# A change to a kernel

A Trainium2 kernel in raw Bass. Each change is traced through the code before it is run; then its result is given, and at the end why.

## The inputs

From the reference program:

~~~python
D_MODEL = 1024
BATCH = 1
SEQ = 1024
DEPTH = 1
DEC_BATCH = 8
DEC_SEQ = 16
PAST_LEN = 512
CHUNK = 64
N_META = 16
EPS = 1e-6
POOL_GROUPS = 4
POOL_WINDOWS = (2, 4, 8, 16)
POOL_GROUP_DIM = D_MODEL // POOL_GROUPS
POOL_WIDTH = POOL_GROUPS * POOL_GROUP_DIM
POOL_STATE = max(POOL_WINDOWS) - 1
N_HEADS = 8
N_KV_HEADS = 2
HEAD_DIM = D_MODEL // N_HEADS
KV_REP = N_HEADS // N_KV_HEADS
Q_WIDTH = N_HEADS * HEAD_DIM
KV_WIDTH = N_KV_HEADS * HEAD_DIM
N_IDX_HEADS = 4
IDX_DIM = 64
IDX_TOPK = 256
IDX_W_SCALE = (N_IDX_HEADS * IDX_DIM) ** -0.5
ATTN_SCALE = HEAD_DIM ** -0.5
QUERY_BLOCK = 128
ROPE_THETA = 500000.0
ROT_FRACTION = 4
IN_WIDTHS = (POOL_WIDTH, Q_WIDTH, KV_WIDTH, KV_WIDTH, N_IDX_HEADS * IDX_DIM, IDX_DIM, N_IDX_HEADS, D_MODEL, D_MODEL)
SPLIT_POINTS = tuple(int(s) for s in np.cumsum(IN_WIDTHS)[:-1])
IN_WIDTH = sum(IN_WIDTHS)
N_EXPERT_GROUPS = 4
EXPERTS_PER_GROUP = 8
N_EXPERTS = N_EXPERT_GROUPS * EXPERTS_PER_GROUP
EXPERT_TOPK = 2
def setup_inputs(seed: int = 0) -> dict:
    key = jax.random.key(seed)
    ks = jax.random.split(key, 22)
    def nrm(k, shape, scale=1.0):
        return jax.random.normal(k, shape, jnp.float32) * scale
    return {
        'x_prompt': nrm(ks[0], (BATCH, SEQ, D_MODEL)),
        'x_sample': nrm(ks[1], (DEC_BATCH, DEC_SEQ, D_MODEL)),
        'cache_k': nrm(ks[2], (DEPTH, DEC_BATCH, N_META + PAST_LEN, N_KV_HEADS, HEAD_DIM)),
        'cache_v': nrm(ks[3], (DEPTH, DEC_BATCH, N_META + PAST_LEN, N_KV_HEADS, HEAD_DIM)),
        'cache_idx_k': nrm(ks[4], (DEPTH, DEC_BATCH, N_META + PAST_LEN, IDX_DIM)),
        'state_pool': nrm(ks[5], (DEPTH, DEC_BATCH, POOL_STATE, POOL_WIDTH)),
        'meta_tokens': nrm(ks[6], (N_META, D_MODEL)),
        'norm_mix_g': 1.0 + nrm(ks[7], (DEPTH, D_MODEL), 0.01),
        'norm_ffn_g': 1.0 + nrm(ks[8], (DEPTH, D_MODEL), 0.01),
        'norm_final_g': 1.0 + nrm(ks[9], (D_MODEL,), 0.01),
        'w_in': nrm(ks[10], (DEPTH, D_MODEL, IN_WIDTH), D_MODEL ** -0.5),
        'w_pool': nrm(ks[11], (DEPTH, POOL_GROUPS, POOL_GROUP_DIM, POOL_GROUP_DIM), POOL_GROUP_DIM ** -0.5),
        'pool_scale': 1.0 + nrm(ks[12], (DEPTH, POOL_WIDTH), 0.01),
        'w_attn_out': nrm(ks[13], (DEPTH, Q_WIDTH, D_MODEL), Q_WIDTH ** -0.5),
        'w_out': nrm(ks[14], (DEPTH, D_MODEL, D_MODEL), D_MODEL ** -0.5),
        'w_router_group': nrm(ks[15], (DEPTH, D_MODEL, N_EXPERT_GROUPS), D_MODEL ** -0.5),
        'b_router_group': nrm(ks[16], (DEPTH, N_EXPERT_GROUPS), 0.01),
        'w_router_expert': nrm(ks[17], (DEPTH, D_MODEL, N_EXPERTS), D_MODEL ** -0.5),
        'b_router_expert': nrm(ks[18], (DEPTH, N_EXPERTS), 0.01),
        'w_expert_gate': nrm(ks[19], (DEPTH, N_EXPERTS, D_MODEL, D_EXPERT), D_MODEL ** -0.5),
        'w_expert_up': nrm(ks[20], (DEPTH, N_EXPERTS, D_MODEL, D_EXPERT), D_MODEL ** -0.5),
        'w_expert_down': nrm(ks[21], (DEPTH, N_EXPERTS, D_EXPERT, D_MODEL), D_EXPERT ** -0.5),
    }
def setup_inputs(seed=0):
    import zlib
    import numpy as np
    out = dict(_drawn_inputs(seed))
    spreads = {}
    factors = {}
    for name, (base, spread) in spreads.items():
        noise = np.random.default_rng([zlib.crc32(name.encode()), seed]).standard_normal(out[name].shape)
        drawn = base * np.exp(spread * noise) if base else spread * noise
        out[name] = jnp.asarray(drawn.astype(out[name].dtype))
    for name, factor in factors.items():
        out[name] = (out[name] * factor).astype(out[name].dtype)
    return out
~~~

## The kernel

This version passes the check below. Parts that the changes do not touch are left out, as marked.

~~~python
import math
from contextlib import ExitStack
import numpy as np
import concourse.bass as bass
from concourse import mybir
F32 = mybir.dt.float32
F32R = mybir.dt.float32r
BF16 = mybir.dt.bfloat16
I32 = mybir.dt.int32
U32 = mybir.dt.uint32
ALU = mybir.AluOpType
ACT = mybir.ActivationFunctionType
AX = mybir.AxisListType
P = 128
# ... lines 15 to 18 left out
DEC_B, DEC_S = 8, 16
PAST = 512
CHUNK = 64
# ... lines 22 to 27 left out
HEADS, KVH, HD, REP = 8, 2, 128, 4
IH, ID = 4, 64
TOPK_P = 256
TOPK_S = (PAST + DEC_S) // 4
CACHE = META + PAST
SK = CACHE + DEC_S
ATTN_SCALE = HD ** -0.5
# ... lines 35 to 43 left out
MASKED = -3.0e38
# ... lines 45 to 56 left out
def build(nc, a):
    ctx = ExitStack()
    with ctx:
# ... lines 60 to 92 left out
        with ExitStack() as key_rest:
            key_rest.enter_context(nc.sbuf_tensor("values_first", [P, 2560], F32))
            k_lo = key_rest.enter_context(nc.sbuf_tensor("keys_lo", [P, KVH, COLS], F32R))
# ... lines 96 to 100 left out
        with ExitStack() as heads_lo_s:
            heads_lo_s.enter_context(nc.sbuf_tensor("sample_stats", [P, 16], F32))
            o_lo_s = heads_lo_s.enter_context(nc.sbuf_tensor("o_lo_sample", [P, HEADS, TOK - SEQ], F32R))
# ... lines 104 to 109 left out
        nbuf_t = sb("nbuf", [P, 1536])
        small = sb("small", [P, 510])
        small_i = sb("small_i", [P, NT * 2 + 3 * NE + 2 + 3], I32)
        sbias = sb("sbias", [P, SK], BF16)
# ... lines 114 to 121 left out
        with ExitStack() as query_parts:
            query_parts.enter_context(nc.sbuf_tensor("sample_first", [P, 7760], F32))
            k_hi = query_parts.enter_context(nc.sbuf_tensor("keys_hi", [P, KVH, SAMPLE0], F32R))
            q_hi = [query_parts.enter_context(nc.sbuf_tensor(f"queries_hi{q}", [P, REP, P], F32R)) for q in range(2)]
# ... lines 126 to 143 left out
        with ExitStack() as heads_lo_p:
            o_lo_p = heads_lo_p.enter_context(nc.sbuf_tensor("o_lo_prompt", [P, HEADS, SEQ], F32R))
# ... lines 146 to 154 left out
        with ExitStack() as first_group:
            first_group.enter_context(nc.sbuf_tensor("first_probs", [P, 1040], F32))
            q_hi_first = first_group.enter_context(nc.sbuf_tensor("first_queries_hi", [P, REP, P], F32R))
# ... lines 158 to 171 left out
        def sm(*dims):
            off = sm_at[0]
            sm_at[0] += int(np.prod(dims))
            assert sm_at[0] <= 510
            return view(small, off, *dims)
        cbf = cbf_raw[:, :].bitcast(BF16)
        ident = consts[:, K_ID:K_ID + P]
# ... lines 179 to 204 left out
        assert sm_at[0] <= 510
# ... lines 206 to 219 left out
        over_row = nbuf_t[:, 1504:1536].bitcast(I32)
# ... lines 221 to 236 left out
        kiC = view(RQ, 3088 + 2560, 4, SK)
        idxd = view(RQ, 7824, IH, 2, ID)
        NREL = 4
        rel = nbuf_t[:, :].rearrange("p (a b) -> p a b", a=NREL)
        vS = view(RK, 0, 10, 256)
        kT = view(RK, 2560, KVH, COLS)
        n_keys = [META + P * (i + 1) for i in range(NPT)]
        s_off = [4896 + sum(n_keys[:i]) for i in range(NPT)]
        sc = [RK[:, s_off[i]:s_off[i] + n_keys[i]] for i in range(NPT)]
        s_off_s = s_off[-1] + n_keys[-1]
        assert s_off_s + SK + 4 <= 10240
        sc_s = RK[:, s_off_s:s_off_s + SK + 4]
        qT = view(RQ, 0, HEADS, TOK)
        zT = view(RQ, 0, 2, COLS)
        wa = view(RQ, 2336, SAMPLE0)
        dT = view(RQ, 3376, 2, TOK)
        sg = view(RQ, 5680, 2, TOK)
        za, zb = view(RS, 0, DEC_B, 31), view(RS, 248, DEC_B, 31)
        nbuf = nbuf_t[:, :].rearrange("p (a b) -> p a b", a=6)
        nflat = nbuf_t[:, :]
        wpool = nflat[:, 0:1024].rearrange("p (g k d) -> p g k d", g=2, k=2)
        zs = nflat[:, 1024:1520].rearrange("p (a b c) -> p a b c", a=2, b=DEC_B)
        PB = [view(RT, 1520, REP, 1040), view(RT, 5680, REP, 1040)]
        PB_FIRST = [RW[:, 4096 + 1040 * r:4096 + 1040 * (r + 1)] for r in range(3)] + [RW[:, 0:1040]]
# ... lines 261 to 266 stand in the diff
        qsb = view(RH, 7376, 3, HEADS * DEC_S)
        wao_raw = [RK[:, 7168 - 3072 * q:7168 - 3072 * q + D].rearrange("p (k n) -> p k n", k=KD) for q in range(3)]
        mT = view(RH, 0, NT, KD, P)
        wout = view(RT, 0, KD, D)
        sB = view(RT, 8192, 2, TOK)
        mtmp = view(RT, 10496, 2, 384)
        x2 = view(RK, 0, NT, D)
        gffn = RK[:, 9216:10240]
        h2 = view(RT, 8192, 2, D)
# ... lines 276 to 296 left out
        def rtile(*dims, dt=None):
# ... lines 298 to 300 left out
            assert r_at[0] <= 1040
# ... lines 302 to 338 left out
        bank = [ctx.enter_context(nc.psum_tensor(f"bank{i}", [P, 512], F32)) for i in range(8)]
# ... lines 340 to 355 left out
        W_AT = [sum(W_STEPS[:n]) for n in range(NPC + 1)]
# ... lines 357 to 360 left out
        for n, (kind, b, c0, wd) in enumerate(PIECES):
# ... lines 362 to 371 left out
        RI = {key: i for i, key in enumerate(ROPED)}
        N_IDX = 18
        N_K = 28
        LOW_AT = {key: n for n, key in enumerate(key for key in ROPED[0:N_IDX] if key[2] < 9)}
# ... lines 376 to 383 left out
        V_FIRST = META + CHUNK
# ... lines 385 to 389 left out
        def key_tile(x, j):
            if j == trs_of(x) - 1:
                return n_keys[x[1]] - CHUNK, CHUNK
# ... lines 393 to 397 left out
        def first_tile(key):
            kind, b, tt = key
            if tt != TILES[kind][0]:
                return None
            return [n for n, pc in enumerate(PIECES) if pc[0:2] == (kind, b)][0]
        SCU = [(i, c, h) for i in range(1, NPT) for c in splits(n_keys[i], 384) for h in range(IH)]
        SCU += [(8, c, h) for c in splits(SK) for h in range(IH)]
        SC_PER_V = 9
        assert SC_PER_V * (10 - V_HEAD) >= len(SCU)
        PG = [("p", i, g) for i in reversed(range(NPT)) for g in range(KVH)]
        NPG = len(PG)
        NG_ALL = NPG + DEC_B
# ... lines 410 to 419 stand in the diff
            return splits(n_keys[x[1]]) if x[0] == "p" else splits(SK)
        def trs_of(x):
            return x[1] + 2 if x[0] == "p" else 2
# ... lines 423 to 429 stand in the diff
            return [1, 2 * len(KEY_CHUNKS) + 2][n] if n < 2 else 3 * len(KEY_CHUNKS) + n + 1
        def rest_at(n):
            return 1 if n == 0 else len(KEY_CHUNKS) + n + 1
        def q_at(x):
            n = PG.index(x)
            return q_hi[n % 2] if n else q_hi_first, (slice(REP * x[2], REP * x[2] + REP), slice(x[1] * P, (x[1] + 1) * P)), n
        def slot_of(x):
            return (PG.index(x) if x[0] == "p" else x[1]) % 2
        def before(x):
            if x[0] == "p":
                n = PG.index(x)
                return PG[n - 2] if n >= 2 else None
            return ("s", x[1] - 2, 0) if x[1] >= 2 else None
# ... lines 443 to 449 left out
        def stat(x, r, kind):
            if x[0] == "p":
                q = 4 * slot_of(x) + r
                return {"least3": mx3[:, q, :], "least": mx1[:, q:q + 1] if len(chunks_of(x)) > 1 else mx3[:, q, 0:1],
                        "sum": rsum[:, q:q + 1], "inv": rinv[:, q:q + 1]}[kind]
            q = 8 * slot_of(x)
            o, w = {"least3": (0, 3), "least": (3, 1), "sum": (5, 1), "inv": (6, 1)}[kind]
            return RS[:, q + o:q + o + w]
        def plan(st):
            nb = trs_of(PG[st]) if st >= 0 else 0
            todo = [(r, m) for r in range(REP) for m in range(len(chunks_of(PG[st + 1])))] if st + 1 < NPG else []
# ... lines 461 to 502 left out
        dve_c = sem("dve_chain")
# ... lines 504 to 519 left out
        a_exp = sem("exp_done")
        a_p = sem("probs_ready")
        a_t = sem("probs_transposed")
        a_te = sem("probs_transposed_evacuated")
        a_o = sem("head_output_done")
        a_oe = sem("head_output_evacuated")
# ... lines 526 to 591 left out
        def _(sp):
# ... lines 593 to 642 left out
            def cache_in(b):
                if b >= 3:
                    sp.wait_ge(a_o, O_AT["s", b - 3, 0] + 1)
# ... lines 646 to 668 left out
            sp.wait_ge(a_oe, NG_ALL)
# ... lines 670 to 741 left out
        def _(pe):
# ... lines 743 to 755 left out
            def h_trans(tt):
                rows = tcols(tt)[1]
                pe.wait_ge(hn_ready, tt + 1)
                for hf in range(2):
                    if tt >= 2:
                        pe.wait_ge(h_ready, 2 * tt - 1 + hf)
                    for q in range(4):
                        k = 4 * hf + q
                        last = nc.tensor.transpose(h_bank(tt, hf)[:, q * P:q * P + rows],
                                                   xin[tt % NX][0:rows, k * P:(k + 1) * P], ident[0:rows, 0:rows])
# ... lines 766 to 781 left out
            def proj_nat(key):
                kind, b, tt = key
                n = [i for i, pc in enumerate(PIECES) if pc[0:2] == (kind, b)][0]
# ... lines 785 to 790 left out
            def trans(key):
# ... lines 792 to 804 left out
                src = nbuf[0:rows, r % 6, :]
                idn = ident[0:rows, 0:rows]
                if kind == "ki":
                    last = nc.tensor.transpose(bk[:, 0:rows], src[:, 0:P], idn)
                elif kind == "qi" and tt == 9:
# ... lines 810 to 812 left out
                else:
                    for j in range(2):
                        last = nc.tensor.transpose(bk[:, j * P:j * P + rows], src[:, j * P:(j + 1) * P], idn)
# ... lines 816 to 859 left out
            def pool_prod(g):
                pe.wait_ge(win_done, 2 * g + 2)
                pe.wait_ge(wp_in[g % 2], 16 * (g // 2 + 1))
                for cc in range(2):
                    for j, (c0, c1) in enumerate(TOK3):
# ... lines 865 to 869 left out
            for n, (kind, b, _, _) in enumerate(PIECES):
# ... lines 871 to 873 left out
                for cc in range(2):
                    for j, (c0, c1) in enumerate(COL3 if kind == "z" else TOK3):
# ... lines 876 to 883 left out
            def qk(x, r, m):
# ... lines 885 to 890 left out
                elif n >= 3:
                    pe.wait_ge(a_sm, n - 2)
                b = logits_bank(x, n)
                if kind == "p":
                    qh, (_, ts_), nq = q_at(x)
                    out, lo = b[:, 0:c1 - c0], o_hi[:, REP * g + r, ts_]
                    if r == 0 and m == 0:
                        pe.wait_ge(qk_high, high_at(nq))
                    if nq < KVH and r == 0:
# ... lines 900 to 905 left out
                    if nq < KVH and r == 0:
                        pe.wait_ge(*((qk_low, m + 2) if nq == 0 else (k_low1, m + 1)))
                    last = mm(out, qh[:, r, :], k_lo[:, g, c0:c1], start=False, stop=True)
                else:
# ... lines 910 to 912 left out
                    kt = kTb[:, i % 3, :].rearrange("p (g n) -> p g n", g=KVH)
                    mm(b[:, 0:c1 - c0], repb[:, i, :], sbias[:, c0:c1], start=True, stop=False,
                       skip_group_check=True)
                    for gg in range(KVH):
                        q_b = qsb[:, i % 3, 64 * gg:64 * gg + 64]
                        last = mm(b[64 * gg:64 * gg + 64, 0:c1 - c0], q_b, kt[:, gg, c0:c1],
                                  start=False, stop=True, skip_group_check=True)
                last.then_inc(a_s, 1)
            def p_trans(x, j):
                t = T_AT[x] + j
                if t >= 2:
                    pe.wait_ge(a_te, t - 1)
                k0, rows = key_tile(x, j)
                for r in range(REP):
                    last = nc.tensor.transpose(bank[3 + t % 2][0:rows, r * P:(r + 1) * P],
                                               probs_of(x, r)[:, k0:k0 + rows], ident)
                last.then_inc(a_t, 1)
            def p_values(x, j):
                g = x[2]
                nb = trs_of(x)
# ... lines 933 to 939 stand in the diff
                       start=False, stop=True, skip_group_check=True).then_inc(a_o, 1)
                else:
                    rows = key_tile(x, j)[1]
                    mm(out[:, :], values[0:rows, :], PT[0:rows, t % 3, :], start=(j == 0), stop=False, skip_group_check=True)
# ... lines 944 to 950 stand in the diff
                    last.then_inc(a_t, 1)
                else:
                    pe.wait_ge(a_te, t)
                    nc.tensor.transpose(bank[3 + (t + 1) % 2][0:32, 0:P], pb[:, 512:SK], ident).then_inc(a_t, 1)
# ... lines 955 to 970 stand in the diff
            pe.wait_ge(selected, NT)
# ... lines 972 to 980 stand in the diff
                        qk(PG[st + 1], r, m)
                for r, m in after:
                    qk(PG[st + 1], r, m)
                pe.wait_ge(zero_ready, 3)
                for j in range(max(nb - 2, 0), nb):
                    if st - 1 in S_STEP:
                        s_trans(S_STEP[st - 1], j - (nb - 2))
                    p_values(PG[st], j)
                if st - 1 in S_STEP:
                    s_values(S_STEP[st - 1])
                if st in S_STEP:
                    for m in range(len(chunks_of(S_STEP[st]))):
                        qk(S_STEP[st], 0, m)
            pe.wait_ge(a_oe, NG_ALL)
            for c in range(KD):
                pe.wait_ge(wao_low, c + 1)
                for j, (c0, c1) in enumerate(TOK3):
# ... lines 998 to 1001 left out
                    for k in range(KD):
                        hi, lo = wao_hi[c % 3][:, k, :], wao_lo[c % 3][:, k, :]
                        mm(out, hi, o_hi[:, k, c0:c1], start=(k == 0), stop=False, skip_group_check=True)
                        if c1 <= SEQ:
                            mm(out, hi, o_lo_p[:, k, c0:c1], start=False, stop=False, skip_group_check=True)
                        else:
                            mm(out[:, 0:SEQ - c0], hi, o_lo_p[:, k, c0:SEQ], start=False, stop=False, skip_group_check=True)
                            mm(out[:, SEQ - c0:c1 - c0], hi, o_lo_s[:, k, :], start=False, stop=False, skip_group_check=True)
                        last = mm(out, lo, o_hi[:, k, c0:c1], start=False, stop=(k == KD - 1), skip_group_check=True)
                    last.then_inc(b6_done, 1)
            def out_half(t, hf, k0, k1):
# ... lines 1013 to 1017 left out
                for k in range(k0, k1):
                    mm(bk, hi[:, k, :], w_out_hi[:, k, cs], start=(k == 0), stop=False, skip_group_check=True)
                    mm(bk, hi[:, k, :], w_out_lo[:, k, cs], start=False, stop=False, skip_group_check=True)
                    last = mm(bk, lo[:, k, :], w_out_hi[:, k, cs], start=False, stop=(k == KD - 1), skip_group_check=True)
                if k1 == KD:
                    last.then_inc(o7_done, 1)
            def out_half_first(hf):
                bk, cs = bank[4 + hf][:, :], slice(hf * 512, (hf + 1) * 512)
                for k in range(KD):
                    pe.wait_ge(wao_high, KD * (1 + hf) + k + 1)
                    mm(bk, m_hi[0][:, k, :], w_out_hi[:, k, cs], start=(k == 0), stop=False, skip_group_check=True)
                pe.wait_ge(m_low, 1)
                for k in range(KD):
                    mm(bk, m_lo[0][:, k, :], w_out_hi[:, k, cs], start=False, stop=False, skip_group_check=True)
                for k in range(KD):
                    pe.wait_ge(wao_low, KD * (1 + hf) + k + 1)
                    last = mm(bk, m_hi[0][:, k, :], w_out_lo[:, k, cs], start=False, stop=(k == KD - 1), skip_group_check=True)
                last.then_inc(o7_done, 1)
            def x2_trans(t, hf):
# ... lines 1037 to 1040 left out
                for j in range(4):
                    k = 4 * hf + j
                    last = nc.tensor.transpose(bank[6 + hf][:, j * P:(j + 1) * P], x2[:, t, k * P:(k + 1) * P], ident)
                last.then_inc(t7_done, 1)
            def logits(t):
# ... lines 1046 to 1048 left out
                for k in range(KD):
                    last = mm(bank[t % 2][:, 0:NG + NE], x2T[:, k, :], wrout[:, k, :], start=(k == 0), stop=(k == KD - 1),
                              skip_group_check=True)
                last.then_inc(lg_done, 1)
            def rank(t):
                pe.wait_ge(hot_ready, t + 1)
                mm(bank[t % 2][:, 64:64 + NE], upper, a_bf[:, t, :], start=True, stop=False, skip_group_check=True)
                mm(bank[t % 2][:, 64:64 + NE], onesb, onehots[:, t, :], start=False, stop=True,
                   skip_group_check=True).then_inc(rank_done, 1)
            def listing(t):
                pe.wait_ge(list_ready, t + 1)
                for q in range(2):
                    last = mm(bank[2][:, 0:2 * NE], r_at_place[:, q, :], r_entry[:, t % 2, q, :], start=(t == 0 and q == 0),
                              stop=(t == NT - 1 and q == 1), skip_group_check=True)
# ... lines 1063 to 1094 left out
            for i in range(WARM):
                mm(bank[3][:, :], ident, consts[:, 0:512], start=True, stop=True)
            def e_trans(e):
                pe.wait_ge(hg_in[e % 3], 16 * (e // 3 + 1))
                for hf in range(2):
# ... lines 1100 to 1103 left out
                    for j in range(4):
                        k = 4 * hf + j
                        last = nc.tensor.transpose(bank[4 + hf][:, j * P:(j + 1) * P], hg[:, e % 3, k * P:(k + 1) * P], ident)
                    last.then_inc(te_done, 1)
            def gate_up(e, slot, par):
                for w, o in ((e_gate(slot), 0), (e_up(slot), P)):
                    for k in range(KD):
                        last = mm(bank[6 + par][:, o:o + P], w[:, k, :], hgT[:, par, k, :],
                                  start=(k == 0), stop=(k == KD - 1), skip_group_check=True)
# ... lines 1113 to 1118 left out
            def gate_up_split(e):
# ... lines 1120 to 1127 left out
                for k in range(KD):
                    mm(out, rowsT_hi[:, par, k, :], high[:, :, k, :], start=(k == 0), stop=False, skip_group_check=True)
                    mm(out, rowsT_hi[:, par, k, :], rest[:, :, k, :], start=False, stop=False, skip_group_check=True)
                pe.wait_ge(rows_low, 2 * e + 2)
                for k in range(KD):
                    last = mm(out, rowsT_lo[:, par, k, :], high[:, :, k, :], start=False, stop=(k == KD - 1),
                              skip_group_check=True)
                last.then_inc(gu_done, 1)
            def turn_act(e):
                pe.wait_ge(act_ready, e + 1)
                nc.tensor.transpose(bank[6 + e % 2][:, 2 * P:3 * P], act_rows[:, e % 2, :], ident).then_inc(act_turned, 1)
# ... lines 1139 to 1171 left out
            for t in range(1, NT, 2):
                pe.wait_ge(tile_in[t], tile_seen[t] + 32)
                for hf in range(2):
# ... lines 1175 to 1177 left out
                    mm(b, ident, x2[:, t, cs], start=False, stop=True).then_inc(y1_pe, 1)
        @block.scalar
        def _(act):
            cp = nc.scalar.copy
            act.dma_start(ident, a["consts"][:, K_ID:K_ID + P]).then_inc(ident_in, 16)
# ... lines 1183 to 1234 left out
            def evac_tr(key):
# ... lines 1236 to 1244 left out
                elif kind == "ki":
                    act.wait_ge(kic_in, 16)
                    for u in range(2):
                        src = bk[64 * u:64 * u + 64, 0:P].rearrange("p (q x) -> p q x", x=32)
# ... lines 1249 to 1256 left out
                elif kind == "qi":
                    act.wait_ge(zero_ready, 1)
                    for u in range(2):
                        dst = qiB[64 * u:64 * u + 64, :, :].rearrange("p h (q x) -> p h q x", x=160)
                        src = bk[64 * u:64 * u + 64, :].rearrange("p (h q x) -> p h q x", h=4, x=32)
# ... lines 1262 to 1264 left out
                elif kind == "k":
                    src = bk[:, 0:256].rearrange("p (g t) -> p g t", g=2)
                    cp(kT[:, :, c0:c0 + rows], src[:, :, 0:rows]).then_inc(tr_evac, 1)
# ... lines 1268 to 1360 left out
            def expo(x, r):
# ... lines 1362 to 1366 left out
                nc.scalar.activation(p, p, ACT.Exp, bias=stat(x, r, "least"), scale=-1.0,
                                     accum_out=stat(x, r, "sum")).then_inc(a_exp, 1)
            def tevac(x, j):
# ... lines 1370 to 1372 left out
                if kind == "p" and j == trs_of(x) - 1:
                    late = bank[3 + t % 2][0:CHUNK, :].rearrange("p (r t) -> p r t", r=REP)[:, :, CHUNK:P]
                    cp(PTC[0:CHUNK, :, :], late).then_inc(a_te, 1)
                elif kind == "p":
                    rows = key_tile(x, j)[1]
                    cp(PT[0:rows, t % 3, :], bank[3 + t % 2][0:rows, :]).then_inc(a_te, 1)
                elif j == 0:
                    cp(PT[:, t % 3, :], bank[3 + t % 2][:, :]).then_inc(a_te, 1)
                else:
                    cp(PT[0:32, t % 3, 0:P], bank[3 + t % 2][0:32, 0:P]).then_inc(a_te, 1)
# ... lines 1383 to 1387 left out
            def q_upper(x):
                qh, (hs, ts_), n = q_at(x)
                if n >= 2:
                    act.wait_ge(a_s, S_AT[PG[n - 2]] + REP * len(chunks_of(PG[n - 2])))
# ... lines 1392 to 1470 left out
            for t in range(1, NT + 1):
# ... lines 1472 to 1485 left out
                else:
                    act.wait_ge(rstd_ready, NT)
                    act.wait_ge(h2_scaled, 1)
                    nc.scalar.activation(h2_last, h2_last, ACT.Copy, scale=tnrm[:, NT - 1, 1:2]).then_inc(h2_ready, 1)
# ... lines 1490 to 1507 left out
            def second_half(y):
# ... lines 1509 to 1511 left out
                nc.scalar.activation(ysb[:, y % 3, 512:1024], bank[2 * (y % 2) + 1][:, :], ACT.Copy,
                                     scale=pos_w[:, y, 1:2]).then_inc(y_act, 1)
# ... lines 1514 to 1547 left out
            for t in range(NT):
                if t % 2 == 0:
                    act.wait_ge(y1_done, t // 2 + 1)
                    nc.scalar.activation(fsq[:, t % 2, :], x2[:, t, :], ACT.Square, scale=1.0 / 32.0,
# ... lines 1552 to 1554 left out
                else:
                    for hf in (1, 0):
                        act.wait_ge(y1_pe, t + 1 - hf)
                        nc.scalar.activation(fsq[:, t % 2, hf * 512:(hf + 1) * 512], bank[t - 1 + hf][:, :], ACT.Square,
                                             scale=1.0 / 32.0, accum_out=fnrm[:, t, hf:hf + 1]).then_inc(fms_ready, 1)
# ... lines 1560 to 1568 left out
        def _(dve):
            tt = nc.vector.tensor_tensor
            ts = nc.vector.tensor_scalar
            stt = nc.vector.scalar_tensor_tensor
            dve_n = [0]
            def link(ins):
                dve_n[0] += 1
                ins.then_inc(dve_c, 1)
                dve.wait_ge(dve_c, dve_n[0])
            def h_rows(tt):
# ... lines 1579 to 1581 left out
                stt(out=x, in0=x, scalar=tnrm[0:rows, tt, 1:2], in1=gmix[0:rows, :],
                    op0=ALU.mult, op1=ALU.mult).then_inc(hn_ready, 1)
# ... lines 1584 to 1636 left out
            link(nc.vector.memset(sc_s[:, SK:SK + 4], 3.0e38))
            for s, (i, (c0, c1), h) in enumerate(SCU):
# ... lines 1639 to 1641 left out
                if h == 0:
                    ts(dst, rel[:, s % NREL, 0:c1 - c0], w, None, ALU.mult).then_inc(sc_acc, 1)
                else:
                    dve.wait_ge(sc_acc, s)
                    stt(out=dst, in0=rel[:, s % NREL, 0:c1 - c0], scalar=w, in1=dst,
                        op0=ALU.mult, op1=ALU.add).then_inc(sc_acc, 1)
            dve.wait_ge(sc_acc, len(SCU))
            for i in range(1, NPT):
                link(nc.vector.memset(sc[i][0:64, n_keys[i] - CHUNK:n_keys[i]], MASKED))
            def rounds(tiles, n):
                base = dve_n[0]
                step = 2 * len(tiles)
                with dve.Fori(0, n) as r:
                    for q, x in enumerate(tiles):
# ... lines 1656 to 1658 left out
                    for q, x in enumerate(tiles):
# ... lines 1660 to 1662 left out
            def bias_of(i):
                if i == 8:
                    ts(sbias[:, :], sc_s[:, 0:SK], BETWEEN, NEG_BIAS, ALU.is_gt, ALU.mult).then_inc(selected, 1)
                    return
                link(ts(sc[i], sc[i], BETWEEN, NEG_BIAS, ALU.is_gt, ALU.mult))
                nc.vector.memset(sc[i][0:64, n_keys[i] - CHUNK:n_keys[i]], NEG_BIAS).then_inc(selected, 1)
            link(nc.vector.memset(sc[0], 0.0))
            nc.vector.memset(sc[0][0:64, n_keys[0] - CHUNK:n_keys[0]], NEG_BIAS).then_inc(selected, 1)
# ... lines 1671 to 1679 left out
            def ttr(x, r):
                kind, i, g = x
                ch = chunks_of(x)
                if r == 0 and before(x):
                    dve.wait_ge(a_t, T_AT[before(x)] + trs_of(before(x)))
                for m, (c0, c1) in enumerate(ch):
# ... lines 1686 to 1688 left out
                    nc.vector.tensor_tensor_reduce(out=probs_of(x, r)[:, c0:c1], in0=logits_bank(x, n)[:, 0:c1 - c0], in1=add,
                                                   scale=-ATTN_SCALE, scalar=-MASKED, op0=ALU.add, op1=ALU.min,
                                                   accum_out=stat(x, r, "least3")[:, m:m + 1]).then_inc(a_sm, 1)
                if len(ch) > 1:
                    dve.wait_ge(a_sm, n + 1)
                    nc.vector.tensor_reduce(stat(x, r, "least"), stat(x, r, "least3")[:, 0:len(ch)], AX.X,
                                            ALU.min).then_inc(a_max, 1)
            def scale(x, r):
                dve.wait_ge(a_exp, U_AT[x] + r + 1)
                link(nc.vector.reciprocal(stat(x, r, "inv"), stat(x, r, "sum")))
                p = probs_of(x, r)[:, 0:chunks_of(x)[-1][1]]
# ... lines 1700 to 1717 stand in the diff
            def q_rest(x):
                qh, (hs, ts_), n = q_at(x)
                dve.wait_ge(qk_high, high_at(n))
                tt(o_hi[:, hs, ts_], qT[:, hs, ts_], qh[:, :, :].bitcast(F32), ALU.subtract).then_inc(qk_low, 1)
            q_rest(PG[0])
            for m, (c0, c1) in enumerate(KEY_CHUNKS):
                dve.wait_ge(qk_high, m + 2)
                tt(k_lo[:, 0, c0:c1], kT[:, 0, c0:c1], k_hi_first[m][:, :].bitcast(F32), ALU.subtract).then_inc(qk_low, 1)
            for r in range(REP):
                ttr(PG[0], r)
                if r >= 1:
                    scale(PG[0], r - 1)
            scale(PG[0], REP - 1)
            dve.wait_ge(pj_done, NU)
            dve.wait_ge(tr_done, len(ROPED))
            nc.vector.memset(zero, 0.0).then_inc(zero_ready, 1)
            nc.vector.memset(PTC[CHUNK:P, :, :], 0.0).then_inc(zero_ready, 1)
            dve.wait_ge(zero_ready, 3)
            q_rest(PG[1])
            for st in STEPS[1:]:
                if st + 1 < NPG:
                    for r in range(REP):
# ... lines 1740 to 1755 stand in the diff
                dve.wait_ge(sbi_in[c % 2], 16 * (c // 2 + 1))
                dve.wait_ge(mu_in[c % 2], 16 * (c // 2 + 1))
                for j, (c0, c1) in enumerate(TOK3):
                    u = 3 * c + j
                    dve.wait_ge(b6_done, u + 1)
                    if u >= 2:
                        dve.wait_ge(m_ready, u - 1)
                    tt(mtmp[:, u % 2, :], bank[u % 4][:, 0:384], sB[:, c % 2, c0:c1], ALU.mult).then_inc(b6_evac, 1)
                    dve.wait_ge(b6_evac, u + 1)
# ... lines 1765 to 1771 left out
            def h2_of(t):
                dve.wait_ge(rstd_ready, t + 1)
                stt(out=h2[:, t % 2, :], in0=x2[:, t, :], scalar=tnrm[:, t, 1:2], in1=gffn,
                    op0=ALU.mult, op1=ALU.mult).then_inc(h2_ready, 1)
            def route(t):
# ... lines 1777 to 1779 left out
                stt(out=r_lg[:, 0:NG], in0=lg[:, 0:NG], scalar=scale_x, in1=rbias[:, 0:NG], op0=ALU.mult, op1=ALU.add)
                link(stt(out=r_lg[:, 8:8 + NE], in0=lg[:, NG:NG + NE], scalar=scale_x, in1=rbias[:, NG:NG + NE],
                         op0=ALU.mult, op1=ALU.add))
                link(nc.vector.max(r_m8g, r_lg[:, 0:8]))
                ts(r_ngm, r_m8g[:, 0:1], -1.0, None, ALU.mult).then_inc(gexp_in, 1)
                link(nc.vector.max_index(r_i8g, r_m8g, r_lg[:, 0:8]))
                link(nc.vector.tensor_copy(r_gsel, r_i8g[:, 0:1]))
                link(ts(r_mk, iota4, r_gsel, None, ALU.is_equal))
                link(ts(r_mk2, r_mk, 1.0, 3.0e38, ALU.subtract, ALU.mult))
# ... lines 1789 to 1794 left out
                ts(r_oh[:, t, 0:NE], iota32, r_if[:, t, 0:1], None, ALU.is_equal)
                link(ts(r_oh[:, t, NE:2 * NE], iota32, r_if[:, t, 1:2], None, ALU.is_equal))
# ... lines 1797 to 1800 left out
                link(ts(r_den, r_ex, 1.0, r_gs, ALU.add, ALU.mult))
                link(nc.vector.reciprocal(pairs[:, t, 0, 1:2], r_den))
                link(tt(pairs[:, t, 1, 1:2], pairs[:, t, 0, 1:2], r_ex, ALU.mult))
                if t >= 2:
                    dve.wait_ge(listed, t - 1)
                for q in range(2):
                    tt(r_entry[:, t % 2, q, :].rearrange("p (e w) -> p e w", w=2),
                       r_oh[:, t, q * NE:(q + 1) * NE].unsqueeze(2).to_broadcast([P, NE, 2]),
                       pairs[:, t, q, :].unsqueeze(1).to_broadcast([P, NE, 2]), ALU.mult)
            def place(t):
                dve.wait_ge(rank_done, t + 1)
                link(nc.vector.tensor_copy(r_rb, bank[t % 2][:, 64:64 + NE]))
                for q in range(2):
                    link(nc.vector.tensor_tensor_reduce(out=r_junk[:, q, :], in0=r_oh[:, t, q * NE:(q + 1) * NE],
                                                        in1=r_rb, scale=1.0, scalar=0.0, op0=ALU.mult, op1=ALU.add,
# ... lines 1816 to 1818 left out
                for q in range(2):
                    last = ts(r_at_place[:, q, :], place_iota, r_rank[:, t, q:q + 1], None, ALU.is_equal)
                last.then_inc(list_ready, 1)
                nc.vector.tensor_copy(entry_w[:, t, :, 1], pairs[:, t, :, 1])
                link(stt(out=r_pos, in0=r_rank[:, t, :], scalar=float(NE), in1=r_if[:, t, :], op0=ALU.mult, op1=ALU.add))
# ... lines 1824 to 1859 left out
            link(ts(heads[:, :, 0], found[:, :, 0], float(SENT), None, ALU.add))
            ts(gidx, heads[:, :, 0], 1, None, ALU.logical_shift_right).then_inc(gidx_ready, 1)
            nc.vector.tensor_copy(pos_w[:, :, 1], found[:, :, 1])
            def overflow_table():
# ... lines 1864 to 1868 left out
                link(nc.vector.tensor_tensor_scan(f_cum, f_one, f_flag.rearrange("p a b -> p (a b)"), 0.0, ALU.mult, ALU.add))
                link(ts(f_junk, f_cum, siota, 0.0, ALU.is_le, ALU.add, accum_out=f_id))
                link(nc.vector.tensor_copy(over_i[:, 0:1], f_id))
                nc.vector.tensor_copy(over_i[:, 1:2], f_cum[:, NE * OVER_J - 1:NE * OVER_J]).then_inc(over_ready, 1)
            def act_of(par):
                tt(actT[:, par, :], silu[:, par, :], bank[6 + par][:, P:2 * P], ALU.mult).then_inc(act_ready, 1)
# ... lines 1875 to 1885 left out
            def first_half(y):
# ... lines 1887 to 1889 left out
                ts(ysb[:, y % 3, 0:512], bank[2 * (y % 2)][:, :], pos_w[:, y, 1:2], None, ALU.mult).then_inc(y_ready, 1)
# ... lines 1891 to 1894 left out
            for e in range(NE):
# ... lines 1896 to 1898 left out
                tt(act_rows[:, e % 2, :], silu[:, e % 2, :], bank[6 + e % 2][:, P:2 * P], ALU.mult).then_inc(act_ready, 1)
# ... lines 1900 to 1910 left out
            with dve.If(n_over > 0):
                with dve.Fori(0, n_over) as it:
                    dve.wait_ge(ov_l, 16 * it + 16)
                    ts(gidx_o, heads_o[:, 0:1], 1, None, ALU.logical_shift_right).then_inc(ov_g, 1)
# ... lines 1915 to 1917 left out
                    ts(ysb[:, 0, 0:512], bank[0][:, :], pos_w_o[:, 1:2], None, ALU.mult)
                    ts(ysb[:, 0, 512:1024], bank[1][:, :], pos_w_o[:, 1:2], None, ALU.mult).then_inc(y_ready, 1)
# ... lines 1920 to 1924 left out
            def final(t):
                dve.wait_ge(frstd_ready, t + 1)
                link(nc.vector.reciprocal(froot[:, t, :], froot[:, t, :]))
                if t % 2 == 0:
                    stt(out=x2[:, t, :], in0=x2[:, t, :], scalar=froot[:, t, :], in1=gfin,
                        op0=ALU.mult, op1=ALU.mult).then_inc(fin_ready, 1)
# ... lines 1931 to 1945 left out
        def _(pool):
            tt = nc.gpsimd.tensor_tensor
            pool_n = [0]
            def link(ins):
                pool_n[0] += 1
                ins.then_inc(pool_c, 1)
                pool.wait_ge(pool_c, pool_n[0])
# ... lines 1953 to 1962 left out
            def rope(key):
# ... lines 1964 to 1987 left out
                if kind == "qi" and ti == 9:
                    link(last)
                    src = nbuf[:, r % 6, :].rearrange("p (h d) -> p h d", h=IH)
# ... lines 1991 to 2041 left out
            def windows(g, cc):
# ... lines 2043 to 2057 left out
                inv = 1.0 / (2 << g)
# ... lines 2059 to 2068 left out
            def gate_mult(g):
                for cc in range(2):
# ... lines 2071 to 2073 left out
                    tt(u, u, sg[:, cc, :], ALU.mult).then_inc(u_done, 1)
# ... lines 2075 to 2094 left out
            def new_keys(b):
                kt = kTb[:, b % 3, :].rearrange("p (g n) -> p g n", g=KVH)
                if b >= 3:
                    pool.wait_ge(a_o, O_AT["s", b - 3, 0] + 1)
# ... lines 2099 to 2126 left out
            for t in range(NT):
# ... lines 2128 to 2131 left out
                if t == NT - 1:
                    pool.wait_ge(x2_ready, 2 * NT)
                    tt(h2_last, x2[:, t, :], gffn, ALU.mult).then_inc(h2_scaled, 1)
# ... lines 2135 to 2164 left out
            with pool.If(n_over > 0):
                pool.wait_ge(dn_done, NE)
                with pool.Fori(0, n_over) as it:
# ... lines 2168 to 2170 left out
                    for o, src in ((0, a["wg"]), (1024, a["wu"])):
                        pool.dma_start(eslot[0][:, o:o + 1024], src[bass.ds(ex, 1), :, :].rearrange("o p c -> p (o c)")).then_inc(ov_w, 16)
# ... lines 2173 to 2184 left out
def _constants():
# ... lines 2186 to 2189 left out
    for t, p in enumerate(pos):
        col = 0
        for rot in (HD // 4, ID // 4):
            half = rot // 2
            inv = np.exp(np.float32(-math.log(500000.0)) * np.arange(half, dtype=np.float32) * np.float32(2.0 / rot))
# ... lines 2195 to 2264 left out
~~~

## The check

Each version is built for the chip and then run in the instruction-level simulator with its race detector on. The run must end, and the outputs must be finite and agree with the reference within bounds. A version can fail by a data race, a semaphore race, a deadlock, NaN or inf, wrong values, a read of memory that it has not written, or a refusal by the build. The simulator fills memory that was never written with NaN and refuses most reads of bytes that still belong to an earlier tile.

## Change 1, to the kernel above

~~~diff
--- before.py
+++ after.py
@@ -261,6 +261,7 @@
         PT = view(RT, 9840, 3, 512)
         PBS = [nbuf_t[:, 0:SK], nbuf_t[:, SK:2 * SK]]
         PTC = view(nbuf_t, 2 * SK, REP, CHUNK)
+        o_rows = nbuf_t[:, 2 * SK + REP * CHUNK:2 * SK + REP * CHUNK + P]
         kTb = view(RH, 0, 3, KVH * SK)
         vb = view(RH, 3 * KVH * SK, 3, 5 * 256)
         zero = RH[:, 7104:7104 + 272]
@@ -410,10 +411,16 @@
         S_STEP = {6 + b: ("s", b, 0) for b in range(DEC_B)}
         STEPS = range(-1, NPG)
         QO, PO = [], []
+        AO, OO, EO = [], [], []
         for st in STEPS:
             QO += PG[st + 1:st + 2] + ([S_STEP[st]] if st in S_STEP else [])
             PO += ([PG[st]] if st >= 0 else []) + ([S_STEP[st - 1]] if st - 1 in S_STEP else [])
-        assert len(QO) == NG_ALL and len(PO) == NG_ALL
+            AO += PG[st + 1:st + 2] + ([S_STEP[st - 1]] if st - 1 in S_STEP else [])
+            OO += [("turned",) + S_STEP[st - 2]] if st - 2 in S_STEP else []
+            OO += ([PG[st]] if st >= 0 else []) + ([S_STEP[st - 1]] if st - 1 in S_STEP else [])
+            EO += ([PG[st]] if st >= 0 else []) + ([S_STEP[st - 2]] if st - 2 in S_STEP else [])
+        assert len(QO) == NG_ALL and len(PO) == NG_ALL and len(AO) == NG_ALL and len(EO) == NG_ALL
+        assert len(OO) == NG_ALL + DEC_B
         def heads_of(x):
             return REP if x[0] == "p" else 1
         def chunks_of(x):
@@ -423,7 +430,9 @@
         U_AT = {x: sum(heads_of(y) for y in QO[:n]) for n, x in enumerate(QO)}
         S_AT = {x: sum(heads_of(y) * len(chunks_of(y)) for y in QO[:n]) for n, x in enumerate(QO)}
         T_AT = {x: sum(trs_of(y) for y in PO[:n]) for n, x in enumerate(PO)}
-        O_AT = {x: n for n, x in enumerate(PO)}
+        A_AT = {x: sum(heads_of(y) for y in AO[:n]) for n, x in enumerate(AO)}
+        O_AT = {x: n for n, x in enumerate(OO)}
+        E_AT = {x: n for n, x in enumerate(EO)}
         IN_PARTS = [(x, r) for x in QO for r in range(heads_of(x)) if len(chunks_of(x)) > 1]
         KEY_CHUNKS = splits(SAMPLE0)
         def high_at(n):
@@ -933,7 +942,7 @@
                 t = T_AT[x] + j
                 pe.wait_ge(a_te, t + 1)
                 if j == 0 and before(x):
-                    pe.wait_ge(a_oe, O_AT[before(x)] + 1)
+                    pe.wait_ge(a_oe, E_AT[before(x)] + 1)
                 out, values = bank[5 + slot_of(x)], vS[:, j, g * HD:(g + 1) * HD]
                 if j == nb - 1:
                     mm(out[:, :].rearrange("p (r t) -> p r t", r=REP)[:, :, CHUNK:P], values, PTC,
@@ -944,7 +953,7 @@
             def s_trans(x, part):
                 pb, t = probs_of(x, 0), T_AT[x]
                 if part == 0:
-                    pe.wait_ge(a_p, U_AT[x] + 1)
+                    pe.wait_ge(a_exp, U_AT[x] + 1)
                     pe.wait_ge(a_te, t - 1)
                     for j in range(4):
                         last = nc.tensor.transpose(bank[3 + t % 2][:, j * P:(j + 1) * P], pb[:, j * P:(j + 1) * P], ident)
@@ -955,16 +964,20 @@
             def s_values(x):
                 i, t, ob = x[1], T_AT[x], bank[7]
                 if i >= 1:
-                    pe.wait_ge(a_oe, O_AT["s", i - 1, 0] + 1)
+                    pe.wait_ge(a_p, A_AT["s", i - 1, 0] + 1)
                 pe.wait_ge(a_te, t + 2)
                 v = vb[:, i % 3, :].rearrange("p (j d) -> p j d", j=5)
-                for gg in range(KVH):
-                    for j in range(5):
-                        src = PT[:, t % 3, j * P:(j + 1) * P] if j < 4 else PT[:, (t + 1) % 3, 0:P]
-                        last = mm(ob[:, 64 * gg:64 * gg + 64], v[:, j, gg * HD:(gg + 1) * HD],
-                                  src[:, 64 * gg:64 * gg + 64], start=(j == 0), stop=(j == 4),
-                                  skip_group_check=True)
+                for j in range(5):
+                    src = PT[:, t % 3, j * P:(j + 1) * P] if j < 4 else PT[:, (t + 1) % 3, 0:P]
+                    for gg in range(KVH):
+                        last = mm(ob[64 * gg:64 * gg + 64, 0:HD], src[:, 64 * gg:64 * gg + 64], v[:, j, gg * HD:(gg + 1) * HD],
+                                  start=(j == 0), stop=(j == 4), skip_group_check=True)
                 last.then_inc(a_o, 1)
+            def s_turn(x):
+                pe.wait_ge(a_p, A_AT[x] + 1)
+                if x[1] >= 1:
+                    pe.wait_ge(a_oe, E_AT["s", x[1] - 1, 0] + 1)
+                nc.tensor.transpose(bank[7][:, P:2 * P], o_rows, ident).then_inc(a_o, 1)
             nat_run(RUN_Q, qk)
             pe.wait_ge(tr_evac, len(ROPED))
             pe.wait_ge(pj_evac, NU)
@@ -972,9 +985,11 @@
             for st in STEPS[1:]:
                 nb, during, after = plan(st)
                 if st >= 0:
-                    pe.wait_ge(a_p, U_AT[PG[st]] + REP)
+                    pe.wait_ge(a_p, A_AT[PG[st]] + REP)
                 for j in range(nb):
                     p_trans(PG[st], j)
+                    if j == 1 and st - 2 in S_STEP:
+                        s_turn(S_STEP[st - 2])
                     if j >= 2:
                         p_values(PG[st], j - 2)
                     for r, m in during[j]:
@@ -1700,18 +1715,25 @@
                 ts(p, p, stat(x, r, "inv"), None, ALU.mult).then_inc(a_p, 1)
             def oevac(x):
                 kind, i, g = x
-                dve.wait_ge(a_o, O_AT[x] + 1)
+                dve.wait_ge(a_o, O_AT[x if kind == "p" else ("turned",) + x] + 1)
                 if kind == "p":
                     hs, t0, t1 = slice(REP * g, REP * g + REP), i * P, (i + 1) * P
                     src = bank[5 + slot_of(x)][:, :].rearrange("p (r t) -> p r t", r=REP)
                     lo = o_lo_p[:, hs, t0:t1]
                 else:
                     hs, t0, t1 = slice(0, HEADS), SEQ + 16 * i, SEQ + 16 * i + 16
-                    src = bank[7][:, 0:P].rearrange("p (r t) -> p r t", r=HEADS)
+                    src = bank[7][:, P:2 * P].rearrange("p (r t) -> p r t", r=HEADS)
                     lo = o_lo_s[:, :, 16 * i:16 * i + 16]
                 hi = o_hi[:, hs, t0:t1]
                 link(nc.vector.tensor_copy(hi, src))
                 tt(lo, src, hi.bitcast(F32), ALU.subtract).then_inc(a_oe, 1)
+            def sample_rows(x):
+                dve.wait_ge(a_exp, U_AT[x] + 1)
+                link(nc.vector.reciprocal(stat(x, 0, "inv"), stat(x, 0, "sum")))
+                dve.wait_ge(a_o, O_AT[x] + 1)
+                if x[1] >= 1:
+                    dve.wait_ge(a_o, O_AT[("turned", "s", x[1] - 1, 0)] + 1)
+                ts(o_rows, bank[7][:, 0:P], stat(x, 0, "inv"), None, ALU.mult).then_inc(a_p, 1)
             dve.wait_ge(selected, NT)
             dve.wait_ge(w_lo_done, W_AT[NPC])
             dve.wait_ge(pj_done, W_LAST[NPC - 2])
@@ -1740,16 +1762,16 @@
                         ttr(PG[st + 1], r)
                         if r >= 2:
                             scale(PG[st + 1], r - 2)
-                        elif r == 0 and st - 1 in S_STEP:
-                            scale(S_STEP[st - 1], 0)
                     for r in (REP - 2, REP - 1):
                         scale(PG[st + 1], r)
                 if st < NPG - 2:
                     q_rest(PG[st + 2])
                 if st >= 0:
                     oevac(PG[st])
+                if st - 2 in S_STEP:
+                    oevac(S_STEP[st - 2])
                 if st - 1 in S_STEP:
-                    oevac(S_STEP[st - 1])
+                    sample_rows(S_STEP[st - 1])
                 if st in S_STEP:
                     ttr(S_STEP[st], 0)
             for c in range(KD):
~~~

### Trace

Step 1. The diff, hunk by hunk.
- `o_rows`: a new view of `nbuf_t`, 128 columns after `PTC`.
- `AO`, `OO`, `EO`: new order lists, with `("turned", ...)` entries and new length asserts.
- `A_AT`, `O_AT`, `E_AT`: indices for `a_p`, `a_o` and `a_oe`.
- `p_values`: its `a_oe` wait now uses `E_AT`.
- `s_trans`: waits on `a_exp` in place of `a_p`.
- `s_values`: waits on `a_p` in place of `a_oe`; operands are swapped, so rows land on partitions in bank 7 columns 0:128.
- `s_turn`: new transpose of `o_rows` into bank 7 columns 128:256, incrementing `a_o`.
- PE loop: `A_AT` wait, and `s_turn` at j == 1.
- DVE: `oevac` reads the turned columns; `sample_rows` is new; the sample `scale` is removed; `oevac` of a sample moves one step later.

Step 2. Space. SK = 16 + 512 + 16 = 544, so `PBS` ends at 1088, `PTC` at 1088 + 256 = 1344, and `o_rows` at 1472. `nbuf_t` holds 1536 columns and `over_row` starts at 1504. There is room. Older users of columns 1344:1472 are `rel`, rope slot 5 of `nbuf`, and `zs`. DVE passes `dve.wait_ge(tr_done, len(ROPED))` and `pj_done` before its first attention steps, and it read `rel` itself earlier. The writers of `zs` are left out; `PTC` already lies inside the `zs` range.

Step 3. `a_p` order. NPG = 16, and S_STEP covers steps 6 to 13. In step st DVE issues four `scale(PG[st + 1], ...)`, then `sample_rows(S_STEP[st - 1])`. `AO` appends `PG[st + 1]`, then `S_STEP[st - 1]`.
- st = -1 gives PG0 only, counts 1 to 4.
- st = 7 gives PG8 at counts 33 to 36, then s0 as 37, so A_AT[s0] = 36.
- st = 14 gives PG15, then s7.
- The total is 64 + 8 = 72.
The counts agree.

Step 4. `a_o` order. In PE step st, `s_turn(S_STEP[st - 2])` sits at j == 1. The PG increment comes at j == nb - 1, which runs after the loop, and `s_values(S_STEP[st - 1])` follows it. `OO` lists turned, PG, sample. At st = 8 that is turned s0, PG8, s1. At st = 15 it is turned s7, then PG15. `trs_of` is i + 2, at least 2, so j == 1 always occurs. The length is 16 + 16 = 32 = NG_ALL + DEC_B. The key `O_AT["s", b - 3, 0]` in `cache_in` and `new_keys` still marks the end of `s_values`, after which the slot b % 3 is free.

Step 5. `a_oe` order. DVE runs `oevac(PG[st])`, then `oevac(S_STEP[st - 2])`, as in `EO`. The last is s7 at st = 15, making 24, which the wait `pe.wait_ge(a_oe, NG_ALL)` needs.

Step 6. Does anything wait in a circle? At st = 8, PE `s_turn(s0)` needs `sample_rows(s0)`, which is in DVE step 7. `sample_rows(s0)` needs `s_values(s0)`, which is in PE step 7 and depends on `a_te` (ACT) and on `a_exp`, itself fed by DVE step 6. In step 8, `oevac(s0)` needs the turn, issued at j == 1 of the same PE step. `s_turn(s1)` at st = 9 needs `a_oe` of s0, which is in DVE step 8. No cycle appears.

Step 7. Values. `PBS` now holds unscaled exponentials, and `s_trans` waits for `a_exp` U_AT + 1, the same ACT order as before. Row 64*gg + q of `ob` holds the sum of that row's probabilities times v. `stat(x, 0, "inv")` is per partition, hence per row, and the transpose restores [HD, 8*16]. The reciprocal is linked before `ts` uses it. The slot's sum is overwritten only after `ttr` of sample i + 2, which DVE issues later. Numerically this is equivalent.

Step 8. Operands. The stationary operand is 128 x 64 and the moving one 128 x 128, with output at partitions 0 or 64. Both gg chains are open together, but on different quadrants. The Trainium skill's PSUM page says a `first_mm` clear covers the bank on the written quadrants only, so neither chain clears the other. All 128 partitions of columns 0:128 are written before `sample_rows` reads them.

Step 9. `o_rows` reuse. `sample_rows(s1)` overwrites it after waiting for `O_AT[("turned", "s", 0, 0)] + 1`, so the PE read of s0's rows is over. That closes.

Step 10. Bank 7, pair by pair.
- `s_turn(i)` (PE write) against `sample_rows(i)` (DVE read): closed by `pe.wait_ge(a_p, A_AT[x] + 1)`.
- `s_turn(i)` against `oevac(i - 1)`: closed by the `a_oe` wait.
- `s_values(i)` (PE write, columns 0:128) against `sample_rows(i - 1)`: closed by the new `a_p` wait.
- `s_values(i)` against `oevac(i - 1)` (DVE read, columns 128:256): this is the open question.

Step 11. Following that pair at st = 8: PE issues `s_turn(s0)`, the `p_values` of PG8, then `s_values(s1)`. The waits of the last are `a_p` ≥ A_AT[s0] + 1, met in DVE step 7, and `a_te` ≥ t + 2, which ACT raises. DVE issues `oevac(PG8)` after the `a_o` of PG8, then `oevac(s0)`, whose `tensor_copy` and subtraction both read `bank[7][:, P:2 * P]`. PE's next wait covering E_AT[s0] is in `s_turn(s1)`, one step later, after `s_values(s1)`. In the other direction, `oevac(s0)` waits only for the turned s0, which precedes `s_values(s1)`. Neither access waits for the other.

Step 12. The columns are disjoint, so the bytes do not clash. Does disjointness suffice? The Trainium skill's PSUM page says that a TensorE write and a VectorE read of one bank and quadrant at the same time collide even at disjoint columns, and that guards must go by bank and quadrant. Both accesses touch all four quadrants of bank 7. The old line `pe.wait_ge(a_oe, O_AT["s", i - 1, 0] + 1)` kept these apart and is gone. The window is real: both streams are released by the end of the same `p_values`. `s_values` is ten fp32 matmuls, while DVE first evacuates PG8. If DVE is still in its scales, PE may finish first, so actual overlap depends on timing. The gap recurs for st = 8 to 14.

Step 13. Weighing. Counters, values, space and waiting order hold. The one fault found is the unordered pair on bank 7, PE `s_values(i)` against DVE `oevac(i - 1)`. It fails the check if the detector goes by bank, and may slip through if it goes by bytes or by actual overlap. The forecast is a PSUM bank conflict, with considerable doubt.

Verdict before the run: it fails with a data race (chance of passing: 46 in 100).

### Result

The version failed with a data race.

~~~text
PsumBankConflict: PSUM bank conflict (core 0): DVE READ(bank7) and the earlier PE WRITE(bank7) both use PSUM bank 7, partitions 0-31, and nothing orders them: the earlier instruction is PE instruction #4351 and engine DVE is only synchronized with PE instructions through #4342.
Prior Instruction I-5652 :  PE Matmult out=[dt.float32@bank7_set:[[512, 64], [1, 128]]] in=[dt.float32@region_h_set+5568:[[9344, 128], [1, 128]], dt.float32@region_t_set+10864:[[11392, 128], [1, 64]]] start_tensor_calc=False stop_tensor_calc=True tile_size=(128, 64) tile_position=(0, 0) 
Current Instruction I-12588 : DVE TensorCopy wait:S[head_output_done]>=10 out=[dt.float32r@o_hi_set+1024:[[9216, 128], [1152, 8], [1, 16]]] in=[dt.float32@bank7_set+128:[[512, 128], [1, 128]]]  update:S[dve_chain]++1
~~~

## Trying a fix

Steps 10 to 12 found this pair. The TensorCopy waiting for `head_output_done` >= 10 is `oevac` of s0: its turned entry has index 9 in `OO`. PE #4351 is a matmul of `s_values` of s1. The replaced `a_oe` wait is the fault; `s_values` must wait for `E_AT["s", i - 1, 0] + 1`.

~~~diff
--- before.py
+++ after.py
@@ -965,5 +965,5 @@
                 i, t, ob = x[1], T_AT[x], bank[7]
                 if i >= 1:
-                    pe.wait_ge(a_p, A_AT["s", i - 1, 0] + 1)
+                    pe.wait_ge(a_oe, E_AT["s", i - 1, 0] + 1)
                 pe.wait_ge(a_te, t + 2)
                 v = vb[:, i % 3, :].rearrange("p (j d) -> p j d", j=5)
~~~

The wait puts both DVE reads of the turned columns before the next sample's matmuls. The dropped `a_p` wait stays covered, since `s_turn` of the same earlier sample already made it on PE. The new risk is a deadlock, because PE now waits for DVE within one step; that `oevac` needs only the turn and the PG output, both issued earlier. Left-out ACT ordering, or a fault hidden so far, leaves some doubt. Chance of passing: 85 in 100.

The patched version passed the check.

The run confirms that the moved wait cures the race; the patched version was not run on a chip. It gives up the overlap of `s_values` with the previous sample's `oevac`, and makes the later `a_oe` wait in `s_turn` redundant. The forecast says "needs only the turn and the PG output"; DVE must also first finish that step's `ttr`, `scale` and `q_rest` calls. Much of ACT's ordering is in left-out lines, so for the absence of a deadlock there the passing run is the evidence, not the printed code.

## Why change 1 failed

The rule is on the Trainium skill's PSUM page: TensorE and VectorE must not use one bank and quadrant at once, even at disjoint columns. In the kernel before the change, the `a_oe` wait in `s_values` kept the two engines apart. The `a_p` wait put in its place is met by `sample_rows` of the earlier sample, one DVE step before that sample's `oevac`.

On a chip, an actual overlap raises `PSUM_COLLISION` and corrupts reads, by the same page; whether these streams overlap there is not run.

The trace in hindsight. The verdict was right, by the real cause: step 10 left the pair open, and steps 11 and 12 followed it to the bank and quadrant rule. One side remark is false. Step 2 says DVE passes `tr_done` and `pj_done` "before its first attention steps"; the printed waits for `NU` and `len(ROPED)` follow `ttr` and `scale` of `PG[0]`. They still precede the first write of `o_rows`, so that closure holds. The other numbers recount: A_AT[s0] = 36, 32 and 24 entries, steps 8 to 14. The result settles step 13's doubt: the checker goes by bank and by missing order, not by bytes or actual overlap. The patched version's pass bears out steps 3 to 6 on the counts and on the absence of a cycle, now with the `a_oe` wait in `s_values`. Step 2 noted that the `zs` writers are left out.

To carry over. When a change splits one PSUM bank into two column ranges and replaces a wait, list every PE write against every VectorE or ScalarE access, read or write, of that bank and quadrant, disjoint columns included, and find the wait that orders each pair.
